# A change to a kernel

A Trainium2 kernel in Tile. Each change is traced through the code before it is run; then its result is given, and at the end why.

## The inputs

From the reference program:

~~~python
D_MODEL = 1024
BATCH = 1
SEQ = 256
DEPTH = 2
CTX_LEN = 256
GRID_W = 64
N_EVEN = (DEPTH + 1) // 2
N_ODD = DEPTH // 2
EPS = 1e-6
CONV_K = 4
MIX_WIDTH = D_MODEL
RG_WIDTH = MIX_WIDTH // 2
RG_BLOCKS = 8
RG_BLOCK = RG_WIDTH // RG_BLOCKS
RG_C = 8.0
DN_HEADS = 4
DN_DK = MIX_WIDTH // (2 * DN_HEADS)
DN_DV = MIX_WIDTH // (2 * DN_HEADS)
DN_CHUNK = 64
HG_HEADS = 4
HG_DF = 128
HG_DI = MIX_WIDTH // (2 * HG_HEADS)
GLA_HEADS = 4
GLA_DK = 64
GLA_DV = MIX_WIDTH // (2 * GLA_HEADS)
GLA_RANK = 16
GLA_GATE_NORM = 16.0
GLA_CHUNK = 32
D_FF = 2816
N_EXPERTS = 8
TOP_K = 2
D_EXPERT = 2816
E_SIZES = (RG_WIDTH, RG_WIDTH, DN_HEADS * (2 * DN_DK + DN_DV), DN_HEADS * DN_DV, 2 * DN_HEADS, 2 * DN_HEADS)
E_IN = sum(E_SIZES)
O_SIZES = (HG_HEADS * HG_DF, HG_HEADS * HG_DF, HG_HEADS * HG_DF, HG_HEADS * HG_DI, HG_HEADS * HG_DI,
           GLA_HEADS * GLA_DK, GLA_HEADS * GLA_DK, GLA_HEADS * GLA_DV, GLA_HEADS * GLA_DV, 2 * GLA_RANK)
O_IN = sum(O_SIZES)
~~~

The reference program's inputs, by name, type and shape:

~~~text
x: float32 [1, 256, 1024]
c: float32 [1, 1024]
ctx: float32 [1, 256, 1024]
c_ctx: float32 [1024]
ada_w: float32 [2, 1024, 6144]
ada_b: float32 [2, 6144]
norm_mix_g: float32 [2, 1024]
norm_ffn_g: float32 [2, 1024]
final_norm_g: float32 [1024]
e_w_in: float32 [1, 1024, 3088]
e_w_out: float32 [1, 1024, 1024]
e_a_conv_w: float32 [1, 4, 512]
e_a_conv_b: float32 [1, 512]
e_a_gate_w: float32 [1, 2, 2, 8, 64, 64]
e_a_gate_b: float32 [1, 2, 2, 512]
e_a_lambda: float32 [1, 2, 512]
e_b_conv_w: float32 [1, 4, 1536]
e_b_a_log: float32 [1, 2, 4]
e_b_dt_bias: float32 [1, 2, 4]
e_b_norm_g: float32 [1, 128]
e_ffn_w_gate: float32 [1, 1024, 2816]
e_ffn_w_up: float32 [1, 1024, 2816]
e_ffn_w_down: float32 [1, 2816, 1024]
o_w_in: float32 [1, 1024, 4128]
o_w_out: float32 [1, 1024, 1024]
o_lb_logits: float32 [2, 512]
o_c_norm_g: float32 [1, 128]
o_d_gate_w2: float32 [1, 2, 16, 256]
o_d_gate_b2: float32 [1, 2, 256]
o_d_norm_g: float32 [1, 128]
o_router_w: float32 [1, 1024, 8]
o_router_b: float32 [1, 8]
o_moe_w_gate: float32 [1, 8, 1024, 2816]
o_moe_w_up: float32 [1, 8, 1024, 2816]
o_moe_w_down: float32 [1, 8, 2816, 1024]
~~~

## The kernel

This version passes the check below. Parts that the changes do not touch are left out, as marked.

~~~python
from contextlib import ExitStack
import numpy as np
import concourse.bass as bass
import concourse.tile as tile
from concourse import mybir
from concourse._compat import with_exitstack
F32 = mybir.dt.float32
F32R = mybir.dt.float32r
I32 = mybir.dt.int32
U32 = mybir.dt.uint32
AF = mybir.ActivationFunctionType
ALU = mybir.AluOpType
AX = mybir.AxisListType
PSUM = bass.MemoryType.PSUM
P = 128
D = 1024
KD = 8
T = 512
L = 256
FF = 2816
FT = FF // P
NE = 8
# ... lines 23 to 30 left out
    first = p < 64
# ... lines 32 to 36 left out
    groups = {
        "base": [("ident", p == f), ("pick", (p + 0 * f) % 32 == 0), ("sel2", j32 == np.arange(2)[None, :])],
        "even": [("tri0", block(64, p, f) & (p <= f)), ("tri1", block(64, p, f) & (p >= f)),
                 ("ind0", first & (f >= 0)), ("ind1", ~first & (f >= 0)),
                 ("same", block(64, p, f)),
                 ("mneg0", np.where(f64 >= j64, 0.0, -1e30)), ("mneg1", np.where(f64 <= j64, 0.0, -1e30)),
# ... lines 43 to 50 left out
    for g, parts in groups.items():
# ... lines 52 to 104 left out
    w_in, o_in = a["e_w_in"][0], a["o_w_in"][0]
# ... lines 106 to 113 left out
        "ada": flat(tiles(a["ada_w"], 256)),
        "w_in": flat(tiles(w_in[:, :3072], 256)),
        "w_out": flat(tiles(a["e_w_out"][0], 256)),
        "f_gate": flat(tiles(a["e_ffn_w_gate"][0], 256)),
        "f_up": flat(tiles(a["e_ffn_w_up"][0], 256)),
        "f_down": down(a["e_ffn_w_down"][0]),
        "o_in": flat(tiles(o_in[:, :4096], 256)),
# ... lines 121 to 127 left out
class Kernel:
    def __init__(self, ctx, tc, I, out, dump=None):
        self.ctx, self.tc, self.nc, self.I, self.out = ctx, tc, tc.nc, I, out
        self.dump = dump or (lambda *a: None)
    def pool(self, name, bufs=1, **kw):
        return self.tc.tile_pool(name=name, bufs=bufs, reuse_waits="tile", **kw)
    def psum(self, st, name, **bufs):
        assert sum(bufs.values()) <= 8
        self.ps = st.enter_context(self.pool(name, space=PSUM))
        self.banks = bufs
    def bank(self, tag):
        return self.ps.tile([P, 512], F32, tag=tag, name="bank_" + tag, bufs=self.banks[tag])
# ... lines 140 to 143 left out
    def setup(self):
        nc, I = self.nc, self.I
        self.base = b = self.ctx.enter_context(self.pool("base"))
        par = b.tile([P, I["par"].shape[1]], F32, name="par")
        nc.sync.dma_start(par, I["par"])
        self.par = {k: par[:, c:c + n] for k, (c, n) in PAR_AT.items()}
        self.cb = self.const(b, "base")
        self.ident = self.cb["ident"]
        self.ones = b.tile([P, P], F32, name="ones")
        nc.gpsimd.memset(self.ones, 1.0)
        self.mean_d = b.tile([P, 32], F32, name="mean_d")
        nc.gpsimd.memset(self.mean_d, 1.0 / D)
        self.eps = b.tile([P, 1], F32, name="eps")
# ... lines 157 to 163 stand in the diff
        for i, name in enumerate(("c", "c_ctx")):
            nc.scalar.activation(self.sT[:, :, i], self.par[name], AF.Silu)
    def open_ring(self, st, raw, split, width):
        self.raw_p = st.enter_context(self.pool("raw", raw))
# ... lines 168 to 204 stand in the diff
        for c in chunks:
            whi, wlo = self.weights(src[c], KD)
            for b in blocks:
                ps = self.bank(tag)[:, :256]
                t = slice(b * P, b * P + P)
                for k in range(KD):
                    mm(ps, lhsT=xhi[:, k, t], rhs=whi(k), start=k == 0, stop=False)
# ... lines 212 to 221 stand in the diff
                nc.tensor.matmul(ps[32 * j:32 * j + 32, :256], lhsT=self.sT[:, k], rhs=w[:, k],
                                 start=k % 2 == 0, stop=k % 2 == 1, tile_position=(0, 32 * j))
            part = self.small.tile([P, 256], F32, name="part", bufs=2)
            nc.vector.tensor_copy(part, ps[:, :256])
            pc = ps[:, 256:260]
            for i in range(2):
                nc.tensor.matmul(pc[:, 2 * i:2 * i + 2], lhsT=part[:, i * P:(i + 1) * P], rhs=self.cb["sel2"],
                                 start=True, stop=True)
            bias = self.par[f"ada_b{l}"][:, 2 * b2:2 * b2 + 2]
# ... lines 231 to 279 stand in the diff
        nc, w = self.nc, self.small
        top, e, z, z2 = [w.tile([P, n], F32, name=f"sp{i}", tag=f"sp{i}_{n}") for i in range(4)]
        nc.vector.tensor_scalar(top, x, scale, 0.0, op0=ALU.mult, op1=ALU.max)
        nc.scalar.activation(e, x, AF.Abs)
        nc.scalar.activation(e, e, AF.Exp, scale=-1.0)
# ... lines 285 to 293 left out
    SEGS = ((0, L, 1), (L, T, 0))
# ... lines 295 to 307 left out
    def even_mixer(self):
        nc, I = self.nc, self.I
        with ExitStack() as st:
# ... lines 311 to 317 left out
                ev.tile([P, 4, 8], F32, name=n) for n in ("g_tok", "bet", "gcj", "dec0", "tail")]
# ... lines 319 to 328 left out
            self.softplus(self.hlam, self.par["e_a_lambda"], 8, scale=-1.0)
            nc.vector.tensor_scalar(self.nlam, self.hlam, -4.0, None, op0=ALU.mult)
            nc.vector.tensor_scalar(self.hlam, self.hlam, 2.0, None, op0=ALU.mult)
            self.hgb = ev.tile([P, 16], F32, name="hgb")
# ... lines 333 to 338 stand in the diff
                xp = s1.enter_context(self.pool("x0"))
# ... lines 340 to 348 stand in the diff
                self.gw = wk.tile([P, 16, 64], F32, name="gw")
                nc.sync.dma_start(self.gw, I["gate_w"])
                self.cbuf = [wk.tile([P, 2, L + 3], F32, name=f"cp{i}") for i in range(2)]
# ... lines 352 to 356 left out
                def qkv(m, ps):
                    part, h = divmod(m - 8, 4)
                    acc = wk.tile([P, T], F32, tag="acc", name="acc", bufs=2)
                    th = wk.tile([P, T], F32, tag="th", name="th", bufs=2)
# ... lines 361 to 367 left out
                    o = kq[:, h, 1 - part]
                    nc.vector.scalar_tensor_tensor(o, th, 1.0, acc, op0=ALU.add, op1=ALU.mult)
# ... lines 370 to 388 stand in the diff
                    self.conv(ps, lambda i: w[:, i * 4 + m:i * 4 + m + 1], b[:, m:m + 1], ya[:, m])
                def ay(m, ps):
                    y, s = [wk.tile([P, T], F32, tag=t, name="ay", bufs=2) for t in ("acc", "th")]
# ... lines 392 to 414 left out
            with ExitStack() as s3:
                self.psum(s3, "ps_out", mm=5, sm=3)
                nc.sync.dma_start(self.res, I["x"])
                yp = s3.enter_context(self.pool("y0"))
                y = self.pair(yp, "y")
                for m in range(4):
# ... lines 421 to 429 stand in the diff
    def back_transpose(self, y, m, src, nb, g, tag):
        nc = self.nc
        ps = self.bank(tag)
# ... lines 433 to 442 left out
    def hilo(self, hi, lo, x):
        self.nc.scalar.activation(hi, x, AF.Copy)
        self.nc.vector.tensor_tensor(lo, x, hi.bitcast(F32), op=ALU.subtract)
# ... lines 446 to 448 left out
        sq = pool.tile([P, n, P], F32, tag="tnsq", name="tnsq", bufs=2)
        ss = pool.tile([P, n], F32, tag="tnss", name="tnss", bufs=2)
        nc.scalar.activation(sq, po, AF.Square)
        nc.vector.tensor_reduce(ss, sq, axis=AX.X, op=ALU.add)
        nc.scalar.activation(ss, ss, AF.Sqrt, bias=self.eps, scale=1.0 / P)
        nc.vector.reciprocal(ss, ss)
        nc.vector.tensor_tensor(sq, po, ss[:, :, None].to_broadcast([P, n, P]), op=ALU.mult)
        nc.vector.tensor_tensor(out, sq, s, op=ALU.mult)
    def gates(self, x, wk, ce, nea):
        nc = self.nc
        mm = nc.tensor.matmul
        xhi, xlo = x
        g_tok, bet = self.g_tok, self.bet
# ... lines 462 to 475 stand in the diff
        nc.scalar.activation(bet, t[:, :, 0:8], AF.Tanh, scale=0.5)
# ... lines 477 to 480 left out
        self.softplus(g_tok.rearrange("p t c -> p (t c)"), xb.rearrange("p t c -> p (t c)"), 32)
        nc.vector.tensor_tensor(g_tok, g_tok, nea[:, None, :].to_broadcast([P, 4, 8]), op=ALU.mult)
        pg = self.bank("c1")
# ... lines 484 to 496 stand in the diff
        nc.scalar.activation(gt, pt, AF.Exp)
        nc.scalar.activation(tail, tail, AF.Exp)
        nc.scalar.activation(dec0, gcj, AF.Exp)
# ... lines 500 to 507 stand in the diff
        nc.vector.reciprocal(rk2, rk2)
        nc.vector.tensor_scalar(eq, q2, EPS, EPS * P, op0=ALU.add, op1=ALU.mult)
        split = "p t (d h) -> p t d h"
        b2, t2 = self.beta2[:, :, :, h2], self.btail[:, :, :, h2]
        nc.vector.tensor_tensor(b2, self.bet.rearrange(split, d=2)[:, :, :, h2],
                                rk2[:, :, None, :].to_broadcast([P, 4, 2, 2]), op=ALU.mult)
        nc.vector.tensor_tensor(t2, b2, self.tail.rearrange(split, d=2)[:, :, :, h2], op=ALU.mult)
        steps = {(0, 0): slice(0, 4, 3), (0, 1): slice(2, 0, -1), (1, 0): slice(1, 3), (1, 1): slice(3, None, -3)}
        for dst, src in ((self.bstep, self.beta2), (self.tstep, self.btail)):
            dst = dst.rearrange("p (f s) h -> p f s h", f=2)
            src = src.rearrange("p (f b) d h -> p f b d h", f=2)
            for (c, b), s in steps.items():
                r = slice(64 * c, 64 * c + 64)
                nc.gpsimd.tensor_copy(dst[r, :, s, h2], src[r, :, b, :, h2])
    def rglru(self, m):
        nc, wk = self.nc, self.wk
        u = self.ya[:, m]
        hs = []
        for d in range(2):
# ... lines 527 to 534 left out
                t = wk.tile([P, T], F32, tag=("acc", "th")[k], name="gate", bufs=2)
# ... lines 536 to 545 left out
            nc.vector.scalar_tensor_tensor(q, t, 1.0, a, op0=ALU.add, op1=ALU.mult)
# ... lines 547 to 554 stand in the diff
                for hi, lo in ((L - 1, None), (T - 1, L - 1)):
                    s = slice(hi, lo, -1)
                    nc.vector.tensor_tensor_scan(q[:, s], a[:, s], x[:, s], q[:, 0:1] if lo else 0.0,
# ... lines 558 to 593 left out
    def delta_prep(self, half, hp):
        nc, ce, kq, g_tok, dp = self.nc, self.ce, self.kq, self.g_tok, self.dp
        mm = nc.tensor.matmul
        b2 = slice(half * 2, half * 2 + 2)
# ... lines 598 to 604 left out
        def bank(*shape):
            ps = self.bank(f"pr{hp}")
            if len(shape) == 3:
                return ps.rearrange("p (a b w) -> p a b w", a=shape[0], b=shape[1])
            return ps.rearrange("p (a w) -> p a w", a=shape[0])
# ... lines 610 to 626 left out
        nt = tile_(2, 2, 2, 64, tag="nt")
        ps = bank(4, 2, 64)
# ... lines 629 to 634 left out
        ps = ps.rearrange("p (b h) i w -> p b h i w", b=2)
# ... lines 636 to 642 left out
        def quad(q):
            return slice(32 * q, 32 * q + 32)
        def bank32():
            return self.bank(f"pr{hp}")[:, :256].rearrange("p (m w) -> p m w", m=8)
        nt = nt.rearrange("p d b h w -> p (d b h) w")
        v, vt, pt = [tile_(8, 32, tag=n) for n in ("v", "vt", "pt")]
# ... lines 649 to 651 left out
        nc.vector.tensor_tensor(v, v, pt, op=ALU.add)
# ... lines 653 to 671 left out
        ps = bank32()
        for m in range(8):
            d = m // 4
            for q, o in zip(early[d], late[d]):
                c = 32 * (1 - d)
                mm(ps[quad(o), m], lhsT=nt[quad(q), m, c:c + 32], rhs=vt[quad(q), m], start=True, stop=True,
                   tile_position=(32 * q, 32 * o))
# ... lines 679 to 681 left out
        ps = bank32()
        for m in range(8):
            d = m // 4
            for q, o in zip(late[d], early[d]):
                mm(ps[quad(o), m], lhsT=pt[quad(q), m], rhs=v[quad(q), m], start=True, stop=True,
# ... lines 687 to 693 stand in the diff
                nc.vector.tensor_scalar(nt[quad(o), 4 * d:4 * d + 4, c:c + 32], ps[quad(o), 4 * d:4 * d + 4],
                                        -1.0, None, op0=ALU.mult)
        ktok, vtok = tile_(2, 2, P, tag="ktok"), tile_(2, 2, P, tag="vtok")
        for dst, src in ((ktok, lambda h, b: kq[:, h, 0, tok(b)]),
                         (vtok, lambda h, b: self.vbuf[:, half, h, b * P:b * P + P])):
# ... lines 699 to 708 left out
    def delta_step(self, half, hp, s, u, state, out):
        nc, dp = self.nc, self.dp
        mm = nc.tensor.matmul
# ... lines 712 to 717 left out
        bank = self.bank(f"c{hp}").rearrange("p (i h w) -> p i h w", i=2, h=2)
# ... lines 719 to 763 left out
        todo = []
# ... lines 765 to 770 left out
        for i, (c, o, l, r, pos) in enumerate(todo):
            first = s == 0 and c not in [q[0] for q in todo[:i]]
# ... lines 773 to 775 left out
    def even_ffn(self):
        nc, I = self.nc, self.I
        mm = nc.tensor.matmul
# ... lines 779 to 802 stand in the diff
                        nc.scalar.activation(h, banks[i], AF.Silu)
                        nc.vector.tensor_tensor(h, h, banks[2 + i], op=ALU.mult)
                        self.hilo(hhi[:, f], hlo[:, f], h)
                    self.ada(1, range(2 * c, 2 * c + (2 if c < 10 else 4)), "b")
                acc = [self.bank("b") for _ in range(KD)]
                for c in range(f0, f1):
                    whi, wlo = self.weights(I["f_down"][c], 2)
# ... lines 810 to 815 left out
                for m in range(KD):
                    if f0 == 0:
                        self.add_res(m, acc[m], vecs[2], self.SEGS)
                        continue
                    self.add_res(m, acc[m], vecs[2], self.SEGS[:1])
# ... lines 821 to 828 stand in the diff
        with ExitStack() as st:
# ... lines 830 to 840 stand in the diff
                self.lf = od.tile([P, 2, 4, T], F32, name="lf")
                self.nf = od.tile([P, 2, 4, T], F32, name="nf")
                self.hq = od.tile([P, 4, L], F32, name="hq")
# ... lines 844 to 857 left out
                nc.vector.reciprocal(oml, oml)
# ... lines 859 to 865 stand in the diff
                    nc.scalar.activation(self.nf[:, d, h], ps, AF.Sigmoid, scale=-1.0)
# ... lines 867 to 870 left out
                def zt(c, b, ps):
# ... lines 872 to 878 stand in the diff
                self.project_tok(w, (6, 7, 12, 13), x, range(4), vt)
                for d in range(2):
                    for h in range(4):
                        nc.scalar.activation(self.lf[:, d, h], self.lf[:, d, h], AF.Ln, scale=oml[:, h:h + 1],
                                             bias=lb[:, h:h + 1])
# ... lines 884 to 897 left out
            with ExitStack() as s3:
                self.psum(s3, "ps_oout", mm=5, sm=3)
                yp = s3.enter_context(self.pool("y1"))
                y = self.pair(yp, "y", L)
# ... lines 902 to 934 stand in the diff
        raw = wk.tile([P, KD, 32], F32, name="lr_raw")
        nc.sync.dma_start(raw, self.I["lr_in"])
        hi, lo = [wk.tile([P, KD, 32], F32R, name="lr_" + n) for n in ("hi", "lo")]
        self.hilo(hi, lo, raw)
        ps = self.bank("mm")
# ... lines 940 to 944 left out
        b2 = self.par["o_d_gate_b2"]
        for d in range(2):
            for i in range(2):
# ... lines 948 to 954 stand in the diff
                nc.scalar.activation(t, t, AF.Exp, scale=-1.0)
                nc.scalar.activation(t, t, AF.Ln, bias=self.ones[:, 0:1])
                nc.vector.tensor_tensor(g, g, t, op=ALU.subtract)
# ... lines 958 to 960 left out
        mm = nc.tensor.matmul
# ... lines 962 to 1003 left out
        ps = self.bank("w")[:, :256].rearrange("p (d w) -> p d w", d=2)
# ... lines 1005 to 1052 left out
    def moe(self):
        nc, I = self.nc, self.I
        mm = nc.tensor.matmul
        with ExitStack() as st:
# ... lines 1057 to 1061 left out
            self.acc = mp.tile([P, KD, L], F32, name="acc")
            self.thi = mp.tile([P, 2, D], F32R, name="thi")
            self.tlo = mp.tile([P, 2, D], F32R, name="tlo")
# ... lines 1065 to 1078 stand in the diff
                        mm(ps[:, b], lhsT=xm[:, k, b * P:(b + 1) * P], rhs=rw[:, k], start=k == 0, stop=k == KD - 1)
                self.route(xp, ps, cm)
                for b in range(2):
                    for i in range(2):
# ... lines 1083 to 1088 left out
                        nc.vector.tensor_tensor(self.tlo[:, b, c], ps, self.thi[:, b, c].bitcast(F32),
                                                op=ALU.subtract)
            wk = st.enter_context(self.pool("mwk"))
            self.experts(wk, 0)
# ... lines 1093 to 1108 stand in the diff
        def tile_(*s):
            self.rn = getattr(self, "rn", 0) + 1
# ... lines 1111 to 1115 left out
        more, same = tile_(NE, NE), tile_(NE, NE)
# ... lines 1117 to 1136 left out
        bank = self.bank("gu")
# ... lines 1138 to 1158 left out
        todo = None
        now = self.gather(wk, pos, 0)
# ... lines 1161 to 1173 left out
        mm = nc.tensor.matmul
# ... lines 1175 to 1178 left out
        for j, (src, dst) in enumerate(zip((self.thi, self.tlo), xg)):
# ... lines 1180 to 1189 left out
        ps = self.bank("tr")
# ... lines 1191 to 1194 left out
        ps = self.bank("tr")
        for b in range(2):
            mm(ps[:, 0:1], lhsT=hot[:, b].bitcast(F32), rhs=self.gate[:, b, e:e + 1], start=b == 0, stop=b == 1)
        gs = wk.tile([P, 1], F32, tag="gslot", name="gslot", bufs=2)
# ... lines 1199 to 1201 left out
        nc, I = self.nc, self.I
        mm = nc.tensor.matmul
# ... lines 1204 to 1206 left out
        for src in (I["m_gate"], I["m_up"]):
# ... lines 1208 to 1221 left out
        ps = self.bank("tr")
# ... lines 1223 to 1225 left out
        hi = wk.tile([P, 512], F32R, tag="hThi", name="hThi", bufs=8)
        lo = wk.tile([P, 512], F32R, tag="hTlo", name="hTlo", bufs=8)
# ... lines 1228 to 1231 left out
        nc, I = self.nc, self.I
        mm = nc.tensor.matmul
        xg, hotT, gs = now
        py = [self.bank("dn") for _ in range(2)]
# ... lines 1236 to 1253 left out
        mm = nc.tensor.matmul
# ... lines 1255 to 1265 left out
    def run(self, inject=None):
        self.setup()
        self.small = self.ctx.enter_context(self.pool("small"))
# ... lines 1269 to 1279 stand in the diff
                self.open_ring(s2, 5, 3, 2048)
                self.moe()
# ... lines 1282 to 1289 left out
    I = {k[3:]: nc.dram_tensor(k, v.shape, mybir.dt.from_np(v.dtype), kind="ExternalInput").ap()
         for k, v in arrays.items()}
# ... lines 1292 to 1298 left out
~~~

## The check

Each version is built for the chip and then run in the instruction-level simulator with its race detector on. The run must end, and the outputs must be finite and agree with the reference within bounds. A version can fail by a data race, a semaphore race, a deadlock, NaN or inf, wrong values, a read of memory that it has not written, or a refusal by the build. The simulator fills memory that was never written with NaN and refuses most reads of bytes that still belong to an earlier tile. Tile gives a tile its slot at its first write; tiles of one tag take their slots in the order in which the code first writes them, while other ready work may be reordered; a deadlock over slots is found when the kernel is built.

## Change 1, to the kernel above

~~~diff
--- before.py
+++ after.py
@@ -157,7 +157,6 @@
         nc.gpsimd.memset(self.eps, EPS)
         self.res_st = self.ctx.enter_context(ExitStack())
         self.res = self.res_st.enter_context(self.pool("res", side="right")).tile([P, KD, T], F32, name="res")
-        nc.sync.dma_start(self.res, I["x"])
         self.vec = [b.tile([P, 48, 2], F32, name=f"vec{l}") for l in range(2)]
         self.sT = b.tile([P, KD, 32], F32, name="sT")
         nc.gpsimd.memset(self.sT, 0.0)
@@ -168,37 +167,46 @@
         self.hi_p = st.enter_context(self.pool("hi", split))
         self.lo_p = st.enter_context(self.pool("lo", split))
         self.width = width
-    def load(self, src):
-        raw = self.raw_p.tile([P, 2048], F32, tag="raw", name="raw")
+    def load(self, src, pool=None):
+        raw = (pool or self.raw_p).tile([P, 2048], F32, tag="raw", name="raw")
         self.nc.sync.dma_start(raw, src)
         return raw
     def weights(self, src, k):
         raw, w = self.load(src), self.width
         n = k * w // 2048
-        parts = []
-        for i in range(2048 // w):
-            hi = self.hi_p.tile([P, w], F32R, tag="hi", name="hi")
-            lo = self.lo_p.tile([P, w], F32R, tag="lo", name="lo")
-            for c in range(0, w, 1024):
-                self.hilo(hi[:, c:c + 1024], lo[:, c:c + 1024], raw[:, i * w + c:i * w + c + 1024])
-            parts.append([t.rearrange("p (k c) -> p k c", k=n) for t in (hi, lo)])
-        return [lambda j, x=x: parts[j // n][x][:, j % n] for x in range(2)]
+        parts = {}
+        def part(i):
+            if i not in parts:
+                hi = self.hi_p.tile([P, w], F32R, tag="hi", name="hi")
+                lo = self.lo_p.tile([P, w], F32R, tag="lo", name="lo")
+                for c in range(0, w, 1024):
+                    self.hilo(hi[:, c:c + 1024], lo[:, c:c + 1024], raw[:, i * w + c:i * w + c + 1024])
+                parts[i] = [t.rearrange("p (k c) -> p k c", k=n) for t in (hi, lo)]
+            return parts[i]
+        return [lambda j, x=x: part(j // n)[x][:, j % n] for x in range(2)]
     def mm3(self, out, whi, wlo, xhi, xlo, start, stop):
         mm = self.nc.tensor.matmul
         mm(out, lhsT=whi, rhs=xhi, start=start, stop=False)
         mm(out, lhsT=whi, rhs=xlo, start=False, stop=False)
         mm(out, lhsT=wlo, rhs=xhi, start=False, stop=stop)
-    def project(self, src, chunks, x, consume, t0=0, t1=T, tag="mm"):
+    def project(self, src, chunks, x, consume, t0=0, t1=T, tag="mm", together=1):
         xhi, xlo = x
-        for c in chunks:
-            whi, wlo = self.weights(src[c], KD)
-            for i in range(2):
-                ps = self.bank(tag)
-                m = slice(i * P, i * P + P)
+        chunks = list(chunks)
+        while chunks:
+            now, chunks = chunks[:together], chunks[together:]
+            jobs = []
+            for c in now:
+                whi, wlo = self.weights(src[c], KD)
+                jobs += [(2 * c + i, whi, wlo, slice(i * P, i * P + P)) for i in range(2)]
+            groups = [jobs] if together > 1 else [[j] for j in jobs]
+            for jobs in groups:
+                ps = [self.bank(tag)[:, :t1 - t0] for _ in jobs]
                 for k in range(KD):
-                    self.mm3(ps[:, :t1 - t0], whi(k)[:, m], wlo(k)[:, m], xhi[:, k, t0:t1], xlo[:, k, t0:t1],
-                             k == 0, k == KD - 1)
-                consume(2 * c + i, ps[:, :t1 - t0])
+                    for o, (_, whi, wlo, m) in zip(ps, jobs):
+                        self.mm3(o, whi(k)[:, m], wlo(k)[:, m], xhi[:, k, t0:t1], xlo[:, k, t0:t1],
+                                 k == 0, k == KD - 1)
+                for o, j in zip(ps, jobs):
+                    consume(j[0], o)
     def project_tok(self, src, chunks, x, blocks, consume, tag="mm"):
         xhi, xlo = x
         mm = self.nc.tensor.matmul
@@ -212,10 +220,10 @@
                     mm(ps, lhsT=xhi[:, k, t], rhs=wlo(k), start=False, stop=False)
                     mm(ps, lhsT=xlo[:, k, t], rhs=whi(k), start=False, stop=k == KD - 1)
                 consume(c, b, ps)
-    def ada(self, l, blocks, tag):
+    def ada(self, l, blocks, tag, pool=None):
         nc = self.nc
         for b2 in blocks:
-            w = self.load(self.I["ada"][24 * l + b2]).rearrange("p (k c) -> p k c", k=KD)
+            w = self.load(self.I["ada"][24 * l + b2], pool).rearrange("p (k c) -> p k c", k=KD)
             ps = self.bank(tag)
             for k in (0, 2, 4, 6, 1, 3, 5, 7):
                 j = k // 2
@@ -231,49 +239,62 @@
             nc.vector.tensor_tensor(self.vec[l][:, 2 * b2:2 * b2 + 2], pc.rearrange("p (i r) -> p i r", i=2),
                                     bias[:, :, None].to_broadcast([P, 2, 2]), op=ALU.add)
     def mod_vectors(self, l, which):
+        gs = self.small.tile([P, KD, 2], F32, name="gs", bufs=2)
+        v = self.vec[l][:, 24 * which:24 * which + 24]
+        return gs, v[:, 0:8], v[:, 16:24]
+    def mod_scale(self, gs, l, which, ks=slice(0, KD)):
+        g = self.par["norm_mix_g" if which == 0 else "norm_ffn_g"][:, l * 8:l * 8 + 8][:, ks]
+        v = self.vec[l][:, 24 * which + 8:24 * which + 16][:, ks]
+        self.nc.vector.scalar_tensor_tensor(gs[:, ks], v, 1.0, g[:, :, None].to_broadcast([P, g.shape[1], 2]),
+                                            op0=ALU.add, op1=ALU.mult)
+    def ssq_add(self, pool, tag, bank, m, segs, bufs=3):
         nc = self.nc
-        g = self.par["norm_mix_g" if which == 0 else "norm_ffn_g"][:, l * 8:l * 8 + 8]
-        v = self.vec[l][:, 24 * which:24 * which + 24]
-        gs = self.small.tile([P, KD, 2], F32, name="gs", bufs=2)
-        nc.vector.scalar_tensor_tensor(gs, v[:, 8:16], 1.0, g[:, :, None].to_broadcast([P, KD, 2]),
-                                       op0=ALU.add, op1=ALU.mult)
-        return gs, v[:, 0:8], v[:, 16:24]
-    def rstd(self, src, n, tag):
+        sq = pool.tile([P, T], F32, tag=tag, name="nsq", bufs=bufs)
+        for a, b, v in segs:
+            nc.scalar.activation(sq[:, a:b], v, AF.Square)
+        n = segs[-1][1] // P
+        for t in range(n):
+            nc.tensor.matmul(bank[:, t:t + 1], lhsT=sq[:, t * P:t * P + P], rhs=self.mean_d[:, 0:1],
+                             start=m == 0 and t == 0, stop=m == KD - 1 and t == n - 1)
+    def first_rstd(self, pool):
         nc = self.nc
+        acc = pool.tile([P, T], F32, name="sqacc")
+        for i in range(2):
+            nc.sync.dma_start(self.res[:, 4 * i:4 * i + 4], self.I["x"][:, 4 * i:4 * i + 4])
+        for k in range(KD):
+            sq = pool.tile([P, T], F32, tag="sq", name="sq", bufs=3) if k else acc
+            nc.scalar.activation(sq, self.res[:, k], AF.Square)
+            if k:
+                nc.vector.tensor_tensor(acc, acc, sq, op=ALU.add)
+        ps = self.bank("sm")
+        for t in range(4):
+            nc.tensor.matmul(ps[:, t:t + 1], lhsT=acc[:, t * P:t * P + P], rhs=self.mean_d[:, 0:1], start=True,
+                             stop=True)
+        return self.rstd_row(self.rstd_col(ps, 4), "sm")
+    def rstd_col(self, bank, n):
+        r = self.small.tile([P, 4], F32, name="rcol", bufs=2)
+        self.nc.scalar.activation(r[:, :n], bank[:, :n], AF.Sqrt, bias=self.eps)
+        self.nc.vector.reciprocal(r[:, :n], r[:, :n])
+        return r[:, :n]
+    def rstd_row(self, r, tag):
         ps = self.bank(tag)
-        for k in (0, 2, 4, 6, 1, 3, 5, 7):
-            j = k // 2
-            sq = self.work.tile([P, T], F32, tag="sq", name="sq", bufs=3)
-            nc.scalar.activation(sq[:, :n], src(k), AF.Square)
-            nc.tensor.matmul(ps[32 * j:32 * j + 32, :n], lhsT=self.mean_d, rhs=sq[:, :n],
-                             start=k % 2 == 0, stop=k % 2 == 1, tile_position=(0, 32 * j))
-        return self.rstd_tail(ps, n, tag)
-    def rstd_tail(self, ps, n, tag):
-        nc = self.nc
-        part = self.work.tile([P, T], F32, tag="sq", name="sqsum", bufs=3)
-        nc.vector.tensor_copy(part[:, :n], ps[:, :n])
-        ps2 = self.bank(tag)
-        nc.tensor.matmul(ps2[:, :n], lhsT=self.cb["pick"], rhs=part[:, :n], start=True, stop=True)
-        rs = self.work.tile([P, T], F32, tag="rs", name="rs", bufs=1)
-        nc.scalar.activation(rs[:, :n], ps2[:, :n], AF.Sqrt, bias=self.eps)
-        nc.vector.reciprocal(rs[:, :n], rs[:, :n])
-        return rs
-    def norm_split(self, src, segs, vecs, x, n, tag):
-        with self.pool("work") as self.work:
-            self._norm_split(src, segs, vecs, x, n, tag)
-    def _norm_split(self, src, segs, vecs, x, n, tag):
-        nc = self.nc
+        n = r.shape[1]
+        for t in range(n):
+            self.nc.tensor.matmul(ps[:, t * P:t * P + P], lhsT=r[:, t:t + 1].to_broadcast([P, P]), rhs=self.ident,
+                                  start=True, stop=True)
+        return ps[:, :n * P]
+    def modulate_split(self, xm, k, vecs, x):
         gs, sh, _ = vecs
-        xhi, xlo = x
-        rs = self.rstd(src, n, tag)
+        for a, b, r in self.SEGS:
+            self.nc.scalar.activation(xm[:, a:b], xm[:, a:b], AF.Identity, scale=gs[:, k, r:r + 1],
+                                      bias=sh[:, k, r:r + 1])
+        self.hilo(x[0][:, k], x[1][:, k], xm)
+    def norm_split(self, pool, tag, segs, rs, vecs, x):
         for k in range(KD):
-            xm = self.work.tile([P, T], F32, tag="xm", name="xm", bufs=2)
-            for a, b, r in segs:
-                nc.vector.scalar_tensor_tensor(xm[:, a:b], src(k)[:, a:b], gs[:, k, r:r + 1], rs[:, a:b],
-                                               op0=ALU.mult, op1=ALU.mult)
-                nc.scalar.activation(xhi[:, k, a:b], xm[:, a:b], AF.Identity, bias=sh[:, k, r:r + 1])
-                nc.vector.scalar_tensor_tensor(xlo[:, k, a:b], xm[:, a:b], sh[:, k, r:r + 1],
-                                               xhi[:, k, a:b].bitcast(F32), op0=ALU.add, op1=ALU.subtract)
+            xm = pool.tile([P, T], F32, tag=tag, name="xm", bufs=3)
+            for a, b, v in segs(k):
+                self.nc.vector.tensor_tensor(xm[:, a:b], v, rs[:, a:b], op=ALU.mult)
+            self.modulate_split(xm, k, vecs, x)
     def pair(self, pool, name, n=T):
         return tuple(pool.tile([P, KD, n], F32R, name=name + s) for s in ("hi", "lo"))
     def softplus(self, out, x, n, scale=1.0):
@@ -333,6 +354,8 @@
             nc.vector.tensor_scalar(self.hgb, self.par["e_a_gate_b"], 0.5, None, op0=ALU.mult)
             hcw = ev.tile([P, 48], F32, name="hcw")
             nc.vector.tensor_scalar(hcw, self.par["e_b_conv_w"], 0.5, None, op0=ALU.mult)
+            self.quarter = ev.tile([P, 1], F32, name="quarter")
+            nc.gpsimd.memset(self.quarter, -0.25)
             hng = ev.tile([P, 1], F32, name="hng")
             nc.vector.tensor_scalar(hng, self.par["e_b_norm_g"], 0.5, None, op0=ALU.mult)
             with ExitStack() as s1:
@@ -340,9 +363,18 @@
                 x = self.pair(xp, "x")
                 with ExitStack() as s0:
                     self.psum(s0, "ps_start", sm=4, a=4)
-                    self.ada(0, range(8), "a")
+                    raw = s0.enter_context(self.pool("raw0", 6))
+                    wp = s0.enter_context(self.pool("work0"))
                     vecs = self.mod_vectors(0, 0)
-                    self.norm_split(lambda k: self.res[:, k], self.SEGS, vecs, x, T, "sm")
+                    for j in range(4):
+                        self.ada(0, (4 + j, j), "a", raw)
+                        if j == 0:
+                            rs = self.first_rstd(wp)
+                        self.mod_scale(vecs[0], 0, 0, slice(2 * j, 2 * j + 2))
+                        for k in (2 * j, 2 * j + 1):
+                            xm = wp.tile([P, T], F32, tag="xm", name="xm", bufs=3)
+                            nc.vector.tensor_tensor(xm, self.res[:, k], rs, op=ALU.mult)
+                            self.modulate_split(xm, k, vecs, x)
                 self.psum(s1, "ps_even", mm=2, pr0=1, pr1=1, c0=1, c1=1, o0=1, o1=1)
                 wk = self.wk = s1.enter_context(self.pool("evin"))
                 dp = self.dp = s1.enter_context(self.pool("delta"))
@@ -370,19 +402,19 @@
                     sq = wk.tile([P, T], F32, tag="th", name="sq", bufs=2)
                     nc.scalar.activation(sq, o, AF.Square)
                     i = 2 * (1 - part) + h % 2
-                    for tb in range(4):
-                        nc.tensor.matmul(self.ssq[:, tb, i:i + 1], lhsT=sq[:, tb * P:tb * P + P],
-                                         rhs=self.ones[:, 0:1], start=True, stop=True)
-                units = []
+                    nc.tensor.matmul(self.ssq[32 * i:32 * i + 32], lhsT=self.ones[:, 0:32], rhs=sq, start=True,
+                                     stop=True, tile_position=(0, 32 * i))
+                units, todo = [], iter(range(8, 24))
                 for hp in range(2):
-                    self.ssq = self.bank(f"pr{hp}")[:, :16].rearrange("p (t c) -> p t c", t=4)
-                    self.project(I["w_in"], (6 + hp, 4 + hp), x, qkv)
-                    self.key_norms(hp)
-                    self.project(I["w_in"], (8 + hp,), x, qkv)
+                    self.ssq = self.bank(f"pr{hp}")
+                    for i, c in enumerate((6 + hp, 4 + hp, 8 + hp)):
+                        self.project(I["w_in"], (c,), x, qkv)
+                        if i == 1:
+                            self.key_norms(hp)
+                        self.ada(0, (next(todo) for _ in range(2 + hp)), f"o{hp}")
                     units.append(self.delta_prep(0, hp))
                 self.dump("kq", kq)
-                self.ada(0, range(8, 16), "o0")
-                self.ada(0, range(16, 24), "o1")
+                self.ada(0, todo, "o1")
                 self.delta(units)
                 def ax(m, ps):
                     w, b = self.par["e_a_conv_w"], self.par["e_a_conv_b"]
@@ -421,9 +453,12 @@
                     self.hilo(y[0][:, m], y[1][:, m], ya[:, m])
                 for h in range(4):
                     self.back_transpose(y, 4 + h, lambda b: self.yt(b // 2)[:, b % 2, h], 4, hng, "sm")
+                ssq = self.bank("sm")
                 def back(m, ps):
                     self.add_res(m, ps, vecs[2], self.SEGS)
+                    self.ssq_add(yp, "sq", ssq, m, [(0, T, self.res[:, m])])
                 self.project(I["w_out"], range(4), y, back)
+                self.rcol = self.rstd_col(ssq, 4)
         self.dump("res_mix0", self.res)
     def yt(self, half):
         return self.vbuf[:, half].rearrange("p h t -> p (h t)").rearrange("p (b h w) -> p b h w", b=2, h=4)
@@ -462,14 +497,21 @@
         raw = wk.tile([P, KD, 16], F32, name="gate_raw")
         nc.sync.dma_start(raw, self.I["gate_in"])
         w = wk.tile([P, KD, 32], F32R, name="gatew")
-        nc.vector.tensor_copy(w[:, :, 0:16], raw)
+        wz = wk.tile([P, KD, 32], F32R, name="gatez")
+        nc.vector.tensor_scalar(wz.rearrange("p k c -> p (k c)"), self.ones[:, 0:1].to_broadcast([P, 256]), 0.0, None,
+                                op0=ALU.mult)
+        for t in (w, wz):
+            nc.vector.tensor_copy(t[:, :, 0:16], raw)
         nc.vector.tensor_tensor(w[:, :, 16:32], raw, w[:, :, 0:16].bitcast(F32), op=ALU.subtract)
-        ps = self.bank("c0").rearrange("p (t c) -> p t c", t=4)
+        ps = self.bank("c0")
+        for k in range(KD):
+            mm(ps[0:32], lhsT=w[:, k], rhs=xhi[:, k], start=k == 0, stop=False, tile_position=(0, 0))
+            mm(ps[0:32], lhsT=wz[:, k], rhs=xlo[:, k], start=False, stop=k == KD - 1, tile_position=(0, 0))
+        both = wk.tile([P, T], F32, tag="acc", name="gboth", bufs=2)[0:32]
+        nc.scalar.activation(both, ps[0:32], AF.Copy)
+        ps = self.bank("c1")[:, :128].rearrange("p (t c) -> p t c", t=4)
         for tb in range(4):
-            for k in range(KD):
-                s = slice(tb * P, tb * P + P)
-                mm(ps[:, tb, 0:32], lhsT=xhi[:, k, s], rhs=w[:, k], start=k == 0, stop=False)
-                mm(ps[:, tb, 0:16], lhsT=xlo[:, k, s], rhs=w[:, k, 0:16], start=False, stop=k == KD - 1)
+            nc.tensor.transpose(ps[:, tb], both[:, tb * P:tb * P + P], self.ident[0:32, 0:32])
         t = wk.tile([P, 4, 16], F32, name="gtmp")
         nc.vector.tensor_copy(t, ps[:, :, 16:32])
         nc.vector.tensor_tensor(t, ps[:, :, 0:16], t, op=ALU.add)
@@ -484,13 +526,12 @@
         pj = pg[:, 0:32].rearrange("p (t c) -> p t c", t=4)
         pe = pg[:, 32:64].rearrange("p (t c) -> p t c", t=4)
         pt = pg[:, 64:128].rearrange("p (n c) -> p n c", n=8)
-        for tb in range(4):
-            for d in range(2):
-                dh = slice(4 * d, 4 * d + 4)
-                mm(pj[:, tb, dh], lhsT=ce[f"tri{d}"], rhs=g_tok[:, tb, dh], start=True, stop=True)
-            mm(pe[:, tb], lhsT=ce["same"], rhs=g_tok[:, tb], start=True, stop=True)
-            for c in range(2):
-                mm(pt[:, 2 * tb + c], lhsT=ce[f"ind{c}"], rhs=g_tok[:, tb], start=True, stop=True)
+        for d in range(2):
+            dh = slice(4 * d, 4 * d + 4)
+            mm(pj[:, :, dh], lhsT=ce[f"tri{d}"], rhs=g_tok[:, :, dh], start=True, stop=True)
+        mm(pe, lhsT=ce["same"], rhs=g_tok, start=True, stop=True)
+        for c in range(2):
+            mm(pt[:, c::2], lhsT=ce[f"ind{c}"], rhs=g_tok, start=True, stop=True)
         gcj, gt, tail, dec0 = self.gcj, self.gt, self.tail, self.dec0
         nc.vector.tensor_copy(gcj, pj)
         nc.vector.tensor_tensor(tail, pe, gcj, op=ALU.subtract)
@@ -500,8 +541,14 @@
         nc.vector.tensor_scalar(dec0, dec0, -1.0, None, op0=ALU.mult)
     def key_norms(self, hp):
         nc = self.nc
+        part = self.wk.tile([P, T], F32, tag="th", name="sqsum", bufs=2)
+        nc.scalar.activation(part, self.ssq, AF.Copy)
+        ps = self.bank(f"pr{hp}")[:, :16].rearrange("p (t c) -> p t c", t=4)
+        for tb in range(4):
+            nc.tensor.matmul(ps[:, tb], lhsT=part[:, tb * P:tb * P + P], rhs=self.ident[:, 0:P:32], start=True,
+                             stop=True)
         h2 = slice(2 * hp, 2 * hp + 2)
-        k2, q2 = self.ssq[:, :, 0:2], self.ssq[:, :, 2:4]
+        k2, q2 = ps[:, :, 0:2], ps[:, :, 2:4]
         nk, rk2, eq = self.nk[:, :, h2], self.rk2[:, :, h2], self.eq[:, :, h2]
         nc.scalar.activation(nk, k2, AF.Sqrt, bias=self.eps)
         nc.vector.tensor_scalar(rk2, k2, EPS, None, op0=ALU.add)
@@ -547,8 +594,8 @@
             nc.scalar.activation(t, t, AF.Sqrt)
             nc.vector.scalar_tensor_tensor(q, q, -4.0, a, op0=ALU.add, op1=ALU.mult)
             nc.vector.tensor_scalar(a, q, -0.5, -1.0, op0=ALU.mult, op1=ALU.add)
-            nc.vector.scalar_tensor_tensor(t, t, -0.25, q, op0=ALU.mult, op1=ALU.mult)
-            nc.gpsimd.tensor_tensor(x, t, x, op=ALU.mult)
+            nc.vector.tensor_tensor(t, t, q, op=ALU.mult)
+            nc.gpsimd.scalar_tensor_tensor(x, t, self.quarter, x, op0=ALU.mult, op1=ALU.mult)
             if d == 0:
                 nc.vector.tensor_tensor_scan(q, a, x, 0.0, op0=ALU.mult, op1=ALU.add)
             else:
@@ -687,7 +734,10 @@
                    tile_position=(32 * q, 32 * o))
         for q in range(4):
             c = 32 * (q % 2)
-            nc.gpsimd.tensor_copy(nt[quad(q), :, c:c + 32], v[quad(q)])
+            if q % 2:
+                nc.scalar.activation(nt[quad(q), :, c:c + 32], v[quad(q)], AF.Copy)
+            else:
+                nc.vector.tensor_copy(nt[quad(q), :, c:c + 32], v[quad(q)])
         for d in range(2):
             c = 32 * (1 - d)
             for o in early[d]:
@@ -779,24 +829,24 @@
         with ExitStack() as st:
             self.psum(st, "ps_ffn", b=8)
             vecs = self.mod_vectors(0, 1)
+            self.mod_scale(vecs[0], 0, 1)
             xp = st.enter_context(self.pool("xf"))
             x = self.pair(xp, "x")
-            self.norm_split(lambda k: self.res[:, k], self.SEGS, vecs, x, T, "b")
             hp = st.enter_context(self.pool("hf"))
+            rs = self.rstd_row(self.rcol, "b")
+            self.norm_split(hp, "h", lambda k: [(0, T, self.res[:, k])], rs, vecs, x)
             lat = self.resl.rearrange("p k (w r) -> p k r w", r=ROWS)
             for f0, f1 in ((0, 6), (6, 11)):
                 hhi = hp.tile([P, 12, T], F32R, tag="hhi", name="hhi")
                 hlo = hp.tile([P, 12, T], F32R, tag="hlo", name="hlo")
                 for c in range(f0, f1):
-                    banks = []
-                    for src in (I["f_gate"], I["f_up"]):
-                        whi, wlo = self.weights(src[c], KD)
-                        for i in range(2):
-                            m = slice(i * P, i * P + P)
-                            ps = self.bank("b")
-                            for k in range(KD):
-                                self.mm3(ps, whi(k)[:, m], wlo(k)[:, m], x[0][:, k], x[1][:, k], k == 0, k == KD - 1)
-                            banks.append(ps)
+                    w = [self.weights(I[n][c], KD) for n in ("f_gate", "f_up")]
+                    banks = [self.bank("b") for _ in range(4)]
+                    for k in range(KD):
+                        for j, ps in enumerate(banks):
+                            m = slice(j % 2 * P, j % 2 * P + P)
+                            whi, wlo = w[j // 2]
+                            self.mm3(ps, whi(k)[:, m], wlo(k)[:, m], x[0][:, k], x[1][:, k], k == 0, k == KD - 1)
                     for i in range(2):
                         f = 2 * (c - f0) + i
                         h = hp.tile([P, T], F32, tag="h", name="h", bufs=3)
@@ -821,8 +871,14 @@
                     nc.vector.scalar_tensor_tensor(
                         lat[:, m], acc[m][:, L:].rearrange("p (r w) -> p r w", r=ROWS), vecs[2][:, m, 0:1],
                         self.res[:, m, L:].rearrange("p (r w) -> p r w", r=ROWS), op0=ALU.mult, op1=ALU.add)
+                    if m == 0:
+                        ssq = self.bank("b")
+                    self.ssq_add(hp, "h", ssq, m, self.res1(m))
+            self.rcol = self.rstd_col(ssq, 4)
         self.dump("res_ffn0", self.res)
         self.dump("resl0", self.resl)
+    def res1(self, k):
+        return [(0, L, self.res[:, k, :L]), (L, T, self.resl[:, k])]
     def odd_mixer(self):
         nc, I = self.nc, self.I
         mm = nc.tensor.matmul
@@ -830,11 +886,12 @@
             with ExitStack() as s1:
                 self.psum(s1, "ps_oin", mm=4, sm=4)
                 vecs = self.mod_vectors(1, 0)
+                self.mod_scale(vecs[0], 1, 0)
                 xp = s1.enter_context(self.pool("x1"))
                 x = self.pair(xp, "x")
-                def src(k):
-                    return [(0, L, self.res[:, k, :L]), (L, T, self.resl[:, k])]
-                self.norm_split2(src, self.SEGS, vecs, x, T, "sm")
+                wk = s1.enter_context(self.pool("oin"))
+                rs = self.rstd_row(self.rcol, "sm")
+                self.norm_split(wk, "dt", self.res1, rs, vecs, x)
                 self.res_st.close()
                 od = st.enter_context(self.pool("odd", side="right"))
                 co = self.co = self.const(od, "odd")
@@ -859,7 +916,6 @@
                 nc.vector.tensor_tensor(lb, ex[:, 1], oml, op=ALU.mult)
                 nc.vector.tensor_scalar(oml, lb, -1.0, 1.0, op0=ALU.mult, op1=ALU.add)
                 nc.vector.tensor_scalar(self.qs, oml, P ** -0.5, None, op0=ALU.mult)
-                wk = s1.enter_context(self.pool("oin"))
                 def ff(m, ps):
                     d, h = divmod(m - 4, 4)
                     nc.scalar.activation(self.lf[:, d, h], ps, AF.Sigmoid)
@@ -872,7 +928,7 @@
                     h = (c - 8) * 2 if c < 14 else 4 + (c - 14) * 2
                     nc.scalar.activation(self.szo[:, b - 2, h:h + 2], ps.rearrange("p (h w) -> p h w", h=2), AF.Silu)
                 w = I["o_in"]
-                self.project(w, range(2, 6), x, ff)
+                self.project(w, range(2, 6), x, ff, together=2)
                 self.decay_d(x, wk)
                 self.project(w, (11,), x, lambda m, ps: nc.scalar.activation(self.gk[:, m - 22], ps, AF.Copy))
                 self.project(w, (10,), x, lambda m, ps: nc.scalar.activation(self.gq[:, m - 20], ps, AF.Copy), L, T)
@@ -902,33 +958,14 @@
                 for h in range(8):
                     g = self.par["o_c_norm_g" if h < 4 else "o_d_norm_g"]
                     self.back_transpose(y, h, lambda b: self.yo[:, b, h], 2, g, "sm")
+                ssq = self.bank("sm")
                 def back(m, ps):
                     nc.vector.scalar_tensor_tensor(self.resl[:, m], ps, vecs[2][:, m, 0:1], self.resl[:, m],
                                                    op0=ALU.mult, op1=ALU.add)
+                    self.ssq_add(yp, "sq", ssq, m, [(0, L, self.resl[:, m])])
                 self.project(I["o_out"], range(4), y, back, 0, L)
+                self.rcol = self.rstd_col(ssq, 2)
         self.dump("resl1", self.resl)
-    def norm_split2(self, src, segs, vecs, x, n, tag):
-        nc = self.nc
-        gs, sh, _ = vecs
-        xhi, xlo = x
-        with self.pool("work") as self.work:
-            ps = self.bank(tag)
-            for k in (0, 2, 4, 6, 1, 3, 5, 7):
-                j = k // 2
-                sq = self.work.tile([P, T], F32, tag="sq", name="sq", bufs=3)
-                for a, b, v in src(k):
-                    nc.scalar.activation(sq[:, a:b], v, AF.Square)
-                nc.tensor.matmul(ps[32 * j:32 * j + 32, :n], lhsT=self.mean_d, rhs=sq[:, :n],
-                                 start=k % 2 == 0, stop=k % 2 == 1, tile_position=(0, 32 * j))
-            rs = self.rstd_tail(ps, n, tag)
-            for k in range(KD):
-                xm = self.work.tile([P, T], F32, tag="xm", name="xm", bufs=2)
-                for (a, b, v), (_, _, r) in zip(src(k), segs):
-                    nc.vector.scalar_tensor_tensor(xm[:, a:b], v, gs[:, k, r:r + 1], rs[:, a:b],
-                                                   op0=ALU.mult, op1=ALU.mult)
-                    nc.scalar.activation(xhi[:, k, a:b], xm[:, a:b], AF.Identity, bias=sh[:, k, r:r + 1])
-                    nc.vector.scalar_tensor_tensor(xlo[:, k, a:b], xm[:, a:b], sh[:, k, r:r + 1],
-                                                   xhi[:, k, a:b].bitcast(F32), op0=ALU.add, op1=ALU.subtract)
     def decay_d(self, x, wk):
         nc = self.nc
         mm = nc.tensor.matmul
@@ -948,7 +985,7 @@
                 ps = self.bank("sm")
                 mm(ps, lhsT=w2[0:32, d, i * P:(i + 1) * P], rhs=lr, start=True, stop=True, tile_position=(0, 0))
                 b = b2[:, d * 2 + i:d * 2 + i + 1]
-                t = wk.tile([P, T], F32, tag="dt", name="dt", bufs=2)
+                t = wk.tile([P, T], F32, tag="dt", name="dt", bufs=3)
                 g = self.ld[:, d, i]
                 nc.scalar.activation(t, ps, AF.Abs, bias=b)
                 nc.vector.tensor_scalar(g, ps, b, 0.0, op0=ALU.add, op1=ALU.min)
@@ -1065,14 +1102,14 @@
             self.gate = mp.tile([P, 2, NE], F32, name="gate")
             self.pos = mp.tile([P, 2, NE], F32, name="pos")
             vecs = self.mod_vectors(1, 1)
+            self.mod_scale(vecs[0], 1, 1)
             with self.pool("mx") as xp:
                 xm = xp.tile([P, KD, L], F32, name="xm")
-                with self.pool("work") as self.work:
-                    rs = self.rstd(lambda k: self.resl[:, k], L, "tr")
-                    for k in range(KD):
-                        nc.vector.scalar_tensor_tensor(xm[:, k], self.resl[:, k], vecs[0][:, k, 0:1], rs[:, :L],
-                                                       op0=ALU.mult, op1=ALU.mult)
-                        nc.scalar.activation(xm[:, k], xm[:, k], AF.Identity, bias=vecs[1][:, k, 0:1])
+                rs = self.rstd_row(self.rcol, "tr")
+                for k in range(KD):
+                    nc.vector.scalar_tensor_tensor(xm[:, k], self.resl[:, k], vecs[0][:, k, 0:1], rs,
+                                                   op0=ALU.mult, op1=ALU.mult)
+                    nc.scalar.activation(xm[:, k], xm[:, k], AF.Identity, bias=vecs[1][:, k, 0:1])
                 ps = self.bank("gu")[:, :16].rearrange("p (b e) -> p b e", b=2)
                 for b in range(2):
                     for k in range(KD):
@@ -1093,16 +1130,18 @@
             with self.tc.If(self.most > P):
                 self.experts(wk, P)
             self.dump("acc", self.acc)
+            ssq = self.bank("gu")
             for k in range(KD):
                 nc.vector.scalar_tensor_tensor(self.resl[:, k], self.acc[:, k], vecs[2][:, k, 0:1], self.resl[:, k],
                                                op0=ALU.mult, op1=ALU.add)
-            with self.pool("work") as self.work:
-                rs = self.rstd(lambda k: self.resl[:, k], L, "tr")
-                g = self.par["final_norm_g"]
-                for k in range(KD):
-                    nc.vector.scalar_tensor_tensor(self.acc[:, k], self.resl[:, k], g[:, k:k + 1], rs[:, :L],
-                                                   op0=ALU.mult, op1=ALU.mult)
-                nc.sync.dma_start(self.out, self.acc)
+                self.ssq_add(wk, "h", ssq, k, [(0, L, self.resl[:, k])], 2)
+            rs = self.rstd_row(self.rstd_col(ssq, 2), "tr")
+            g = self.par["final_norm_g"]
+            for k in range(KD):
+                nc.vector.scalar_tensor_tensor(self.acc[:, k], self.resl[:, k], g[:, k:k + 1], rs,
+                                               op0=ALU.mult, op1=ALU.mult)
+                if k % 2:
+                    nc.sync.dma_start(self.out[:, k - 1:k + 1], self.acc[:, k - 1:k + 1])
     def route(self, xp, ps, cm):
         nc = self.nc
         mm = nc.tensor.matmul
@@ -1269,11 +1308,14 @@
         with ExitStack() as st:
             self.resl = st.enter_context(self.pool("resl")).tile([P, KD, L], F32, name="resl")
             with ExitStack() as s1:
-                self.open_ring(s1, 2, 3, 1024)
                 if inject is None:
-                    self.even_mixer()
+                    with ExitStack() as s0:
+                        self.open_ring(s0, 2, 3, 1024)
+                        self.even_mixer()
+                    self.open_ring(s1, 3, 4, 1024)
                     self.even_ffn()
                 else:
+                    self.open_ring(s1, 3, 4, 1024)
                     inject(self)
                 self.odd_mixer()
             with ExitStack() as s2:
~~~

### Trace

1. The diff, hunk by hunk.
   - `setup`: the load of `self.res` is removed.
   - `load`/`weights`: optional pool, and hi/lo parts are made on first use.
   - `project`: `together` chunks interleaved over k.
   - `ada`: takes a pool.
   - Norm helpers: `mod_scale`, `ssq_add`, `first_rstd`, `rstd_col`, `rstd_row`, `modulate_split`, `norm_split` replace the old ones.
   - `even_mixer`: `quarter` tile, pool `raw0` (6 slots), `work0`, start loop over j, `ssq` in quadrants of bank `pr{hp}`, `ada` spread over `o0`/`o1`, residual squares in an `sm` bank.
   - `gates`: 32-row product in `c0`, transposes into `c1`, merged matmuls in `pg`.
   - `key_norms`: a second `pr{hp}` bank.
   - `rglru`: -0.25 moves to a GpSimd op. `delta_prep`: copies to ScalarE and VectorE.
   - `even_ffn`, `odd_mixer`, `decay_d` (`dt` 3 slots), `moe`, `run` (ring 2/3 then 3/4).

2. Who writes `res` before its first read? `first_rstd` does, by two DMAs of columns 0:4 and 4:8, and the Square activations follow. The first `xm` product, `tensor_tensor(xm, self.res[:, k], rs)`, comes after `first_rstd` at j = 0. Closed for the main path. Indexing `I["x"]` and `self.out` on dim 1 needs three-dimensional arrays; each formerly met a [P, KD, n] tile whole in one DMA, and the declarations are left out.

3. Start loop. `ada(0, (4 + j, j), ...)` writes `vec[:, 8+2j:10+2j]` and `vec[:, 2j:2j+2]`. `mod_scale` with ks = 2j..2j+1 reads columns 8+2j and 9+2j of `vec` and writes `gs[:, 2j:2j+2]`. `modulate_split` at k = 2j, 2j+1 reads exactly those `gs` entries and shifts. For j = 0 that is blocks 4, 0; for j = 3 blocks 7, 3 and k = 6, 7. Every value is written before it is read. `rs` is one `sm` bank of four, with no later claim on `sm` in `s0`.

4. Does the new norm compute the same number? `ssq_add` gives out[token, t] = sum over partitions of sq/1024, `rstd_col` takes Sqrt with eps and the reciprocal. `rstd_row` multiplies the column, broadcast as lhsT, by `ident`: out[m, n] = r[n]. Each 128-column block starts and stops alone, so all 512 columns are written. The VectorE products take one PSUM input (`rs`) and one SBUF tensor, within the one-PSUM-input rule.

5. Is the one start in `ssq_add` enough? At m = 0, t = 0 start is true and clears the bits of the bank on four quadrants, since M = 128. Column 0 is overwritten and set. t = 1..3 find clear bits and overwrite; m = 1..7 find set bits and add. The Trainium skill's PSUM page names this idiom: the start flag only on the first matmul in the bank, other groups in disjoint columns. Other groups use other banks while `ssq` lives. With n = 2 the last is m = 7, t = 1.

6. The ninth bank in `even_ffn`. Tag `b` has 8 slots and `acc` holds all eight. `ssq = self.bank("b")` comes at m = 0, and its first write follows `add_res` and the `lat` op, the last printed readers of `acc[0]`. So `acc[0]` is released without waiting on `ssq`, and no cycle arises. `res1(m)` reads `res[:, m, :L]` and `resl[:, m]`, both just updated.

7. Could lazy parts deadlock or reuse a slot early? Width 1024 gives n = 4, parts k 0-3 and 4-7. In FFN the order of hi tiles is gate0, up0, gate1, up1: four, with four slots. The next gate0 waits for matmuls at k = 3, already issued. Raw: gate, up, first `ada` fill three; the second `ada` load waits for gate's raw, whose last split is at k = 4, earlier in code. In `odd_mixer` `together=2` yields four jobs and four `mm` banks; all consumers come before the next group's banks. In the even ring each chunk uses two of three hi slots. The down weights have n = 1, parts 0 and 1; the f_down inner lines are left out, but the lookup interface is unchanged. No cycle.

8. `todo` iterator: 16 blocks, 8..23. hp = 0 takes 3 x 2 = 6, hp = 1 takes 3 x 3 = 9, sum 15; the last goes to `self.ada(0, todo, "o1")`. No generator runs dry. The gate and FFN blocks of `vec[0]` are therefore all written.

9. Key norms. For i = 0..3 the matmul writes 32 partitions at 32i, with M = 32 from `ones[:, 0:32]` and column tile 32i matching the output start. Chunk 6+hp is part 1 and gives i = 0, 1; chunk 4+hp gives 2, 3. `key_norms` runs after both, so all 128 rows exist for the Copy. Then the second `pr{hp}` bank waits for the first, whose last reader is that Copy. rhs `ident[:, 0:P:32]` selects rows 0, 32, 64, 96, so columns 0:2 are k and 2:4 are q. Does V's `qkv` touch the old bank? It formerly ran after `key_norms` too; its early exit would lie at left-out lines.

10. `gates`. `w` holds hi in 0:16 and lo in 16:32; `wz` holds hi and zeros. The zero write precedes the copy on VectorE, and Tile orders the overlap. Rows 0:16 get hi·xhi + hi·xlo, rows 16:32 lo·xhi. The transposes take K = 32 rows of `both` against `ident[0:32, 0:32]` and give [128, 32] per tb, 4 x 32 = 128 columns. The sum of halves is as before. The single `c1` slot passes to `pg` after the transposed values are read. In `pg`, `pt[:, c::2]` covers n = 2tb + c, and `pj` uses disjoint columns, each group closed in one matmul.

11. `rglru`: formerly t·(-0.25)·q then times x; now t·q, then `(t · quarter) · x`, the same product. `quarter` is memset before use, and t and x are wk tiles. GpSimd never touches PSUM here. The Trainium skill does not say whether GpSimd takes this op; that remains a risk. The `nt` copies cover 32-partition slices with equal quadrants on both sides.

12. Pools. `oin` now opens before `odd`, but `odd` and `res` are on the right side, so `res_st.close()` still closes the top there. Tag `dt` is 3 in both places, `h` in `hf` 3 in all three. The mwk `h` tag has its other uses left out. The even ring closes with `s0` before the new ring opens: stack order holds. Growth in odd is 56 - 40 = 16 KiB of ring plus a few KiB; totals cannot be formed from printed lines.

13. Final: `acc[:, k]` is rewritten after `ssq_add` has used `resl`, and each DMA sends k-1:k+1 after both are written.

14. Weighing: no printed line produces a fault. The riskiest new access is the ninth `b` bank, closed by its first write standing after the last printed readers of `acc[0]`. Residual risk is a build refusal, over space in the odd phase or the GpSimd operand. The forecast is a pass.

Verdict before the run: it passes the check (chance of passing: 77 in 100).

### Result

The version was refused by the build.

~~~text
ValueError: I-3492: Engine Pool is invalid for TensorScalarPtr instruction. Must be DVE. A scalar_tensor_tensor runs only on the Vector engine (DVE), and the compiler refuses the program. Use nc.vector.scalar_tensor_tensor
  line 1326, in kernel_body: Kernel(ctx, tc, I, out).run()
  line 1314, in run: self.even_mixer()
  line 438, in even_mixer: self.rglru(m)
  line 598, in rglru: nc.gpsimd.scalar_tensor_tensor(x, t, self.quarter, x, op0=ALU.mult, op1=ALU.mult)
~~~

## Trying a fix

Step 11 named this risk: `nc.gpsimd.scalar_tensor_tensor` with `self.quarter` becomes TensorScalarPtr, which Pool may not run. A repair must keep -0.25 in a VectorE op; the earlier pair does so and leaves GpSimd its plain product. No other printed Pool call has this form.

~~~diff
--- before.py
+++ after.py
@@ -355,6 +355,4 @@
             hcw = ev.tile([P, 48], F32, name="hcw")
             nc.vector.tensor_scalar(hcw, self.par["e_b_conv_w"], 0.5, None, op0=ALU.mult)
-            self.quarter = ev.tile([P, 1], F32, name="quarter")
-            nc.gpsimd.memset(self.quarter, -0.25)
             hng = ev.tile([P, 1], F32, name="hng")
             nc.vector.tensor_scalar(hng, self.par["e_b_norm_g"], 0.5, None, op0=ALU.mult)
@@ -595,6 +593,6 @@
             nc.vector.scalar_tensor_tensor(q, q, -4.0, a, op0=ALU.add, op1=ALU.mult)
             nc.vector.tensor_scalar(a, q, -0.5, -1.0, op0=ALU.mult, op1=ALU.add)
-            nc.vector.tensor_tensor(t, t, q, op=ALU.mult)
-            nc.gpsimd.scalar_tensor_tensor(x, t, self.quarter, x, op0=ALU.mult, op1=ALU.mult)
+            nc.vector.scalar_tensor_tensor(t, t, -0.25, q, op0=ALU.mult, op1=ALU.mult)
+            nc.gpsimd.tensor_tensor(x, t, x, op=ALU.mult)
             if d == 0:
                 nc.vector.tensor_tensor_scan(q, a, x, 0.0, op0=ALU.mult, op1=ALU.add)
~~~

Both restored instructions were built and checked in the version before the change, and the product is still -0.25·t·q·x. Dropping `quarter` removes a tile that nothing printed reads any more. The build stopped in `rglru`, so everything later, such as the larger ring beside `oin` and `odd`, the ninth `b` bank and the split output DMAs, has not yet been built. A space or slot refusal there is the main remaining risk; a pass is more likely. Chance of passing: 76 in 100.

The patched version passed the check.

The run confirms that moving the multiplication by -0.25 back to VectorE cures the refusal, and that nothing later in the build or simulation fails; the patched version was not run on a chip. The patch gives up the change's `rglru` hunk and `quarter`, and adds no ordering beyond the earlier pair. Keeping `t * q` and running the last product as `nc.vector.scalar_tensor_tensor` is another place to mend, untested. The removal of `quarter` was not tested alone. The try says that a repair must keep -0.25 in a VectorE op, which is too strict: the message refuses only the `scalar_tensor_tensor` on Pool. ScalarE can also multiply by a constant, so the factor could go there before a plain product on GpSimd, which is untested as well.

## Why change 1 failed

The deciding rule comes from the message: a `scalar_tensor_tensor` runs on VectorE only. Before the change the arithmetic was split along that line, with the scalar factor in a VectorE op and only a plain two-tensor product on GpSimd. Moving the factor turned that product into the refused form.

On a chip. The build refuses this version, so no program exists and nothing reaches a chip.

The trace in hindsight. Step 11 stopped short. It checked the product, the memset and the absence of PSUM, but left the engine's acceptance of the op as a residual risk. Step 14 repeated the risk and still forecast a pass. Its statement that no printed line produces a fault is false, since the GpSimd line stands in the diff, and it named the ninth `b` bank as the riskiest access instead. The patched version passed with that bank and the larger rings in place.

The printed code gave a warning. Every other printed `scalar_tensor_tensor` is on `nc.vector`, while the other printed GpSimd calls are `memset`, `tensor_copy` and `tensor_tensor`. That pattern is no proof, but a new pairing of engine and instruction with no support should have ranked first and lowered the stated chance.

One point is also incomplete, though what it says holds. Step 7 says that the second `ada` load in the FFN loop waits for gate's raw tile. Each trip loads gate, up and one `ada` block into three slots, and the next block takes gate's slot, as said. The trip with four blocks goes on to recycle up's slot and the first `ada` block's slot too.

To carry over. When a change moves an instruction to another engine or gives an engine a form that it does not run elsewhere in the kernel, settle first whether that engine takes that form. In this case `scalar_tensor_tensor` is accepted on the Vector engine only, while a plain `tensor_tensor` product also runs on GpSimd.
